# A change to a kernel

A Trainium2 kernel in raw Bass. Each change is traced through the code before it is run; then its result is given, and at the end why.

## The inputs

From the reference program:

~~~python
D_MODEL = 1024
BATCH = 1
SEQ = 256
DEPTH = 2
CHUNK = 64
N_MIXERS = 2
D_FF = 256 * ((8 * D_MODEL // 3 + 255) // 256)
RMS_EPS = 1e-6
L2_EPS = 1e-6
SC_WIDTH = 3
GDN_HEAD_DIM = 128
GDN_K_HEADS = D_MODEL // 128
GDN_V_HEADS = 2 * GDN_K_HEADS
GDN_KEY_DIM = GDN_K_HEADS * GDN_HEAD_DIM
GDN_VAL_DIM = GDN_V_HEADS * GDN_HEAD_DIM
GDN_CONV_WIDTH = 4
GDN_CONV_DIM = 2 * GDN_KEY_DIM + GDN_VAL_DIM
GDN_IN_DIM = GDN_CONV_DIM + GDN_VAL_DIM + 2 * GDN_V_HEADS
N_SC_LAYERS = (DEPTH + 1) // 2
N_GDN_LAYERS = DEPTH // 2
N_NORMS = 6
DEPTH_2 = 1
NSA_HEADS = 8
NSA_KV_HEADS = 2
NSA_HEAD_DIM = 64
NSA_GROUP = NSA_HEADS // NSA_KV_HEADS
NSA_WIDTH = NSA_HEADS * NSA_HEAD_DIM
CMP_BLOCK = 32
CMP_STRIDE = 16
SLC_BLOCK = 64
SLC_TOPK = 16
WINDOW = 512
Q_BLOCK = 128
FORCE_SCORE = 1e4
NEG_INF = -1e30
RWKV_HEADS = 8
RWKV_HEAD_DIM = 64
RWKV_WIDTH = RWKV_HEADS * RWKV_HEAD_DIM
DECAY_RANK = 64
ICLR_RANK = 64
VRES_RANK = 32
GATE_RANK = 128
LNX_EPS = 1e-5 * RWKV_HEAD_DIM
EPS = 1e-6
def setup_inputs(seed=0):
    out = dict(first_inputs(seed))
    for name, value in second_inputs(seed + 1).items():
        if name != "x":
            out[name + "_2"] = value
    return out
def setup_inputs(seed=0):
    import zlib
    import numpy as np
    out = dict(_drawn_inputs(seed))
    spreads = {}
    factors = {'gdn_dt_bias': 53.976,
     'gdn_norm_w': 4.634,
     'qk_gain_2': 8.0,
     'cmp_pe_2': 7.28,
     'rwkv_w_up_2': 4.495,
     'rwkv_k_k_2': 34.162,
     'rwkv_k_a_2': 3.441,
     'rwkv_ln_w_2': 3.864,
     'rwkv_ln_b_2': 23.71,
     'gdn_a_log': 8.0}
    for name, (base, spread) in spreads.items():
        noise = np.random.default_rng([zlib.crc32(name.encode()), seed]).standard_normal(out[name].shape)
        drawn = base * np.exp(spread * noise) if base else spread * noise
        out[name] = __import__('jax').numpy.asarray(drawn.astype(out[name].dtype))
    for name, factor in factors.items():
        out[name] = (out[name] * factor).astype(out[name].dtype)
    return out
~~~

## The kernel

This version passes the check below. Parts that the changes do not touch are left out, as marked.

~~~python
from contextlib import ExitStack
import numpy as np
import concourse.bass as bass
from concourse import mybir
F32 = mybir.dt.float32
F32R = mybir.dt.float32r
ALU = mybir.AluOpType
ACT = mybir.ActivationFunctionType
AX = mybir.AxisListType
P = 128
SEQ = 256
TB = SEQ // P
# ... lines 13 to 155 left out
def build(nc, ins, out, stages):
# ... lines 157 to 184 left out
    with ctx:
# ... lines 186 to 239 left out
        aux = [ctx.enter_context(nc.psum_tensor(f"aux{i}", [P, GW], F32)) for i in range(2)]
# ... lines 241 to 259 left out
        xh_ready = sem("xh_ready")
        xl_ready = sem("xl_ready")
# ... lines 262 to 287 left out
        place, earlier, count = [], [], [0] * 4
# ... lines 289 to 317 left out
        def load(sp, t):
            gi, k0, kn = tiles[t]
            n = width[gi]
            _, w, cols, piece, _ = groups[gi]
            if t >= RAWS:
                wait_used(sp, t - RAWS)
            dst = raw[t % RAWS][:, 0:kn * n].rearrange("p (k n) -> p k n", k=kn)
            if groups[gi][0].startswith("mix_pn"):
                for h in range(2):
                    src = w[h * 256 + k0 * 64:h * 256 + (k0 + kn) * 64, cols[0]:cols[0] + n].rearrange("(k p) c -> p k c", p=64)
                    sp.dma_start(dst[h * 64:(h + 1) * 64], src).then_inc(landed[t % RAWS], 16)
                return
            rows = w.rearrange("(k p) c -> p k c", p=P)[:, k0:k0 + kn, :]
            for h in range(2):
                if len(cols) == 2:
                    sp.dma_start(dst[:, :, h * piece:(h + 1) * piece], rows[:, :, cols[h]:cols[h] + piece]).then_inc(landed[t % RAWS], 16)
                else:
                    ks = slice(h * kn // 2, (h + 1) * kn // 2)
                    sp.dma_start(dst[:, ks, :], rows[:, ks, cols[0]:cols[0] + n]).then_inc(landed[t % RAWS], 16)
        split = dict(high=0, low=0)
        def high_to(act, last):
            while split["high"] <= min(last, len(tiles) - 1):
                t = split["high"]
                gi, _, kn = tiles[t]
                n = kn * width[gi]
                act.wait_ge(landed[t % RAWS], 32 * (t // RAWS + 1))
                if t >= HIGHS:
                    wait_used(act, t - HIGHS)
                nc.scalar.activation(high[t % HIGHS][:, 0:n], raw[t % RAWS][:, 0:n], ACT.Copy).then_inc(high_ready, 1)
                split["high"] += 1
        def low_to(dve, last):
            while split["low"] <= min(last, len(tiles) - 1):
                t = split["low"]
                gi, _, kn = tiles[t]
                n = kn * width[gi]
                dve.wait_ge(high_ready, t + 1)
                nc.vector.tensor_tensor(low[t % RAWS][:, 0:n], raw[t % RAWS][:, 0:n],
                                high[t % HIGHS][:, 0:n].bitcast(F32), ALU.subtract).then_inc(low_ready, 1)
                split["low"] += 1
        def stream_act(act, gi):
            high_to(act, tiles_of[gi][-1] + AHEAD)
        def stream_dve(dve, gi):
            low_to(dve, tiles_of[gi][-1] + AHEAD)
        def tile_products(pe, t, tb, xa, xb, before=None):
            gi, k0, kn = tiles[t]
            n, k = width[gi], groups[gi][4]
            if tb == 0:
                pe.wait_ge(low_ready, t + 1)
            if k0 == 0 and earlier[gi][tb]:
                pe.wait_ge(left(gi, tb), earlier[gi][tb])
            o = at_acc(gi, tb)[:, 0:n]
            for kk in range(kn):
                if before is not None:
                    before(k0 + kk, tb)
                wh = high[t % HIGHS][:, kk * n:(kk + 1) * n]
                wl = low[t % RAWS][:, kk * n:(kk + 1) * n]
                a, b = (x(k0 + kk, tb) if callable(x) else x[:, k0 + kk, tb * P:(tb + 1) * P] for x in (xa, xb))
                nc.tensor.matmul(o, a, wh, start=(k0 + kk == 0), stop=False)
                nc.tensor.matmul(o, a, wl, start=False, stop=False)
                mm = nc.tensor.matmul(o, b, wh, start=False, stop=(k0 + kk == k - 1))
            if k0 + kn == k:
                mm.then_inc(acc_ready[tb], 1)
            elif tb == 1:
                mm.then_inc(used, 1)
        def products(pe, gi, xa, xb, before=None, at_=None, then=None, at2=None, then2=None):
            for i, t in enumerate(tiles_of[gi]):
                if then is not None and i == at_:
                    then()
                if then2 is not None and i == at2:
                    then2()
                for tb in range(TB):
                    tile_products(pe, t, tb, xa, xb, before)
        def first_products(pe, s):
            before = wait_x(pe, s)
            ts = tiles_of[s.head]
            for tb in range(TB):
                for i, t in enumerate(ts):
                    if tb == 0 and i == len(ts) - 1:
                        turn_x(pe, s, 1, 0)
                    tile_products(pe, t, tb, xh, xl, before)
                if tb == 0:
                    turn_x(pe, s, 1, 1)
        def tail_of(gi):
            ts = sorted(tiles_of[gi] + tiles_of[gi + 1])
            n = 4 if groups[gi][0] in half_first else 5
            return ts[:-n], ts[-n:]
        def last_products(pe, gi, s, xa, xb, before=None, then={}, skip=0):
            body, tail = tail_of(gi)
            for i, t in enumerate(body):
                if i < skip:
                    continue
                if i in then:
                    then[i]()
                for tb in range(TB):
                    tile_products(pe, t, tb, xa, xb, before)
            for t in tail:
                tile_products(pe, t, 0, xa, xb, before)
            for i, t in enumerate(tail):
                if s is not None and i >= len(tail) - 2:
                    turn_x(pe, s, 0, i - len(tail) + 2)
                tile_products(pe, t, 1, xa, xb, before)
        def free_unit(pe, u):
            if u >= 2:
                pe.wait_ge(tr_free[u % 2], u // 2)
        def keep_clock(pe, count, bank=aux[1]):
            for _ in range(count):
                nc.tensor.matmul(bank[:, 0:P], ident[:, :], ones[:, :], start=True, stop=True)
        def turn_x(pe, s, tb, h):
            u = s.norm_unit + 2 * tb + h
            free_unit(pe, u)
            if s.n:
                pe.wait_ge(res_ready, 4 * (s.n - 1) + 2 * tb + h + 1)
            else:
                pe.wait_ge(res_in[tb][h], 16)
            for i in range(4):
                mm = nc.tensor.transpose(tr[u % 2][:, i * P:(i + 1) * P], res[:, tb, (4 * h + i) * P:(4 * h + i + 1) * P], ident[:, :])
            mm.then_inc(tr_ready, 1)
        def x_high(act, s, tb, hs=range(2)):
            for h in hs:
                u = s.norm_unit + 2 * tb + h
                act.wait_ge(tr_ready, u + 1)
                for i in range(4):
                    ch = 4 * h + i
                    nc.scalar.activation(xh[:, ch, tb * P:(tb + 1) * P], tr[u % 2][:, i * P:(i + 1) * P], ACT.Copy,
                                         scale=s.g0(ch)).then_inc(xh_ready, 1)
# ... lines 443 to 451 stand in the diff
        def wait_x(pe, s):
            def before(k, tb):
                h, i = k // 4, k % 4
                u = s.norm_unit + 2 * tb + h
                if i < 3:
                    pe.wait_ge(xl_ready, 12 * s.n + 3 * (2 * tb + h) + i + 1)
                else:
                    pe.wait_ge(tr_free[u % 2], u // 2 + 1)
            return before
        def rms_act(act, s, tb):
            if s.n == 0:
                for h in range(2):
                    act.wait_ge(res_in[tb][h], 16)
            nc.scalar.activation(work[:, tb, :], res[:, tb, :], ACT.Square, scale=1.0 / 32,
                                 accum_out=pss[:, tb:tb + 1]).then_inc(pre_sq, 1)
        def rms_dve(dve, s, tb):
            dve.wait_ge(pre_sq, TB * s.n + tb + 1)
            nc.vector.tensor_scalar(pms[:, tb:tb + 1], pss[:, tb:tb + 1], EPS, None, ALU.add).then_inc(pre_ms, 1)
        def rms_pool(pool, s):
            for tb in range(TB):
                pool.wait_ge(pre_ms, TB * s.n + tb + 1)
                nc.gpsimd.tensor_tensor(prs[:, tb:tb + 1], pms[:, tb:tb + 1], mhalf[:, 0:1],
                                        ALU.pow).then_inc(pre_rstd, 1)
        def rms_known(eng, s):
            eng.wait_ge(pre_rstd, TB * (s.n + 1))
        def branch_square(act, s, c, tb):
            act.wait_ge(acc_ready[tb], s.out + c + 1)
            nc.scalar.activation(prod[c][tb][:, :], at_acc(s.out + c, tb)[:, :], ACT.Square, scale=D ** -0.5 / s.factor,
                                 accum_out=ssq[:, tb, c:c + 1]).then_inc(post_sq[tb], 1)
        def branch_copy(act, s, c, tb):
            act.wait_ge(acc_ready[tb], s.out + c + 1)
            nc.scalar.activation(work[:, tb, c * GW:(c + 1) * GW], at_acc(s.out + c, tb)[:, :],
                                 ACT.Copy).then_inc(left(s.out + c, tb), 1)
        def branch_gain(dve, s, c, tb):
            dve.wait_ge(post_sq[tb], 2 * s.norm + c + 1)
            dve.wait_ge(gain_in[s.norm % 2], 16 * (s.norm // 2 + 1))
            nc.vector.tensor_tensor(work[:, tb, c * GW:(c + 1) * GW], at_acc(s.out + c, tb)[:, :],
                                    gain[s.norm % 2][:, c * GW:(c + 1) * GW], ALU.mult).then_inc(left(s.out + c, tb), 1)
        def branch_add(dve, s, tb):
            if s.norm is not None:
                dve.wait_ge(post_sq[tb], 2 * s.norm + 2)
                nc.vector.tensor_scalar(msq[:, tb:tb + 1], ssq[:, tb, 1:2], ssq[:, tb, 0:1], EPS / s.factor ** 2,
                                        ALU.add, ALU.add).then_inc(post_ms, 1)
                if s.half_first:
                    branch_gain(dve, s, 0, tb)
                branch_gain(dve, s, 1, tb)
                dve.wait_ge(post_rstd, TB * s.norm + tb + 1)
            for c in range(2):
                if s.last:
                    dve.wait_ge(acc_ready[tb], s.out + c + 1)
                    h = res[:, tb, c * GW:(c + 1) * GW]
                    nc.vector.tensor_tensor(h, h, at_acc(s.out + c, tb)[:, :], ALU.add).then_inc(res_ready, 1)
                    continue
                wait_left(dve, s.out + c, tb)
                h, w = res[:, tb, c * GW:(c + 1) * GW], work[:, tb, c * GW:(c + 1) * GW]
                if s.norm is not None:
                    x = nc.vector.scalar_tensor_tensor(h, w, rstd[:, tb:tb + 1], h, ALU.mult, ALU.add)
                else:
                    x = nc.vector.tensor_tensor(h, h, w, ALU.add)
                x.then_inc(res_ready, 1)
        def branch_pool(pool, s):
            for tb in range(TB):
                pool.wait_ge(post_ms, TB * s.norm + tb + 1)
                nc.gpsimd.tensor_tensor(rstd[:, tb:tb + 1], msq[:, tb:tb + 1], mhalf[:, 0:1], ALU.pow).then_inc(post_rstd, 1)
        def between_act(act, s, nxt):
            body, tail = tail_of(s.out)
            if s.last:
                high_to(act, tail[-1])
                return
            one = branch_square if s.norm is not None else branch_copy
            if not s.half_first:
                high_to(act, tiles_of[s.out][-1] + AHEAD)
                for tb in range(TB):
                    one(act, s, 0, tb)
            high_to(act, tail[-1] + HIGHS - len(tail))
            if s.half_first:
                one(act, s, 0, 0)
            one(act, s, 1, 0)
            if nxt is not None:
                high_to(act, tail[-1] + HIGHS - len(tail) + 2)
                x_high(act, nxt, 0)
                high_to(act, tail[-1] + HIGHS - len(tail) + 3)
# ... lines 534 to 536 left out
            if nxt is not None:
                high_to(act, tail[-1] + HIGHS - 1)
# ... lines 539 to 541 left out
        def between_dve(dve, s, nxt):
            body, tail = tail_of(s.out)
            if not s.half_first:
                low_to(dve, tiles_of[s.out][-1] + AHEAD)
# ... lines 546 to 548 left out
            low_to(dve, tail[-1] + HIGHS - len(tail))
            branch_add(dve, s, 0)
            if nxt is not None:
                low_to(dve, tail[-1] + HIGHS - len(tail) + 2)
                x_low(dve, nxt, 0)
                low_to(dve, tail[-1] + HIGHS - len(tail) + 3)
            branch_add(dve, s, 1)
            if nxt is not None:
                low_to(dve, tail[-1] + HIGHS - 1)
# ... lines 558 to 565 left out
        def gain_sp(sp, n, vector):
            if n:
                sp.wait_ge(res_ready, 4 * n)
            sp.dma_start(gain[n % 2][:, :], vector.partition_broadcast(P)).then_inc(gain_in[n % 2], 16)
# ... lines 570 to 598 left out
        class Ffn:
# ... lines 600 to 612 left out
            def sp(self, sp):
                gain_sp(sp, self.norm, self.gain)
# ... lines 615 to 627 left out
            def act(self, act, nxt):
# ... lines 629 to 636 left out
                high_to(act, tiles_of[self.out][1] + AHEAD)
                hidden_high(act, FG - 1, self.unit + FG - 1)
                between_act(act, self, nxt)
            def dve(self, dve, nxt):
# ... lines 641 to 646 left out
                low_to(dve, tiles_of[self.out][1] + AHEAD)
# ... lines 648 to 651 left out
        class ShortConv:
# ... lines 653 to 665 left out
            def sp(self, sp):
                gain_sp(sp, self.norm, ins["norm_g"][0, 3, :])
# ... lines 668 to 706 left out
            def act(self, act, nxt):
# ... lines 708 to 717 left out
                for g in range(2):
                    gi = self.b + g
                    if g:
                        high_to(act, tiles_of[gi][1] + AHEAD)
# ... lines 722 to 730 left out
                high_to(act, tiles_of[self.out][1] + AHEAD)
# ... lines 732 to 755 left out
            def dve(self, dve, nxt):
# ... lines 757 to 764 left out
                low_to(dve, tiles_of[self.b + 1][1] + AHEAD)
# ... lines 766 to 770 left out
                low_to(dve, tiles_of[self.out][1] + AHEAD)
# ... lines 772 to 873 left out
        class GatedDelta:
# ... lines 875 to 1022 left out
            def sp(self, sp):
                gain_sp(sp, self.norm, ins["norm_g"][1, 3, :])
            def small_sp(self, sp):
                if self.norm:
                    sp.wait_ge(res_ready, 4 * self.norm)
                sp.dma_start(self.s_alog[:, :], ins["gdn_a_log"][0].partition_broadcast(P)).then_inc(self.g_small_in, 16)
                sp.dma_start(self.s_dtb[:, :], ins["gdn_dt_bias"][0].partition_broadcast(P)).then_inc(self.g_small_in, 16)
# ... lines 1030 to 1296 left out
            def act(self, act, nxt):
                rms_known(act, self)
                for g in range(4):
# ... lines 1300 to 1305 left out
                    high_to(act, tiles_of[gi][1] + AHEAD)
# ... lines 1307 to 1351 left out
                for h in range(2):
                    high_to(act, body[9 + h] + AHEAD)
                    self.turn_act(act, 3, h)
                between_act(act, self, nxt)
            def dve(self, dve, nxt):
                rms_known(dve, self)
                for g in range(4):
# ... lines 1359 to 1361 left out
                    low_to(dve, tiles_of[self.qk_groups[g]][1] + AHEAD)
# ... lines 1363 to 1397 left out
                for h in range(2):
                    low_to(dve, body[9 + h] + AHEAD)
# ... lines 1400 to 1440 left out
            def fill_act(self, act):
                for i, gi in enumerate(self.v + self.z):
                    for t in tiles_of[gi]:
                        high_to(act, t + AHEAD)
# ... lines 1445 to 1458 left out
                for t in body[:8]:
                    high_to(act, t + AHEAD)
                    yield
                    yield
            def fill_dve(self, dve):
                body, _ = tail_of(self.out)
                for t in [t for gi in self.v + self.z for t in tiles_of[gi]] + body[:8]:
                    low_to(dve, t + AHEAD)
# ... lines 1467 to 1851 left out
        class Mixer:
# ... lines 1853 to 1946 left out
            def sp(self, sp):
                pass
            def w1_sp(self, sp):
                if self.post:
                    sp.wait_ge(res_ready, 4 * (self.post - 1))
                for c in range(2):
                    for a in range(2):
                        sp.dma_start(self.w1[64 * a:64 * a + 64, c], ins["cmp_w1_2"][0, c].rearrange("(l two) d e -> two d l e", two=2)[a]).then_inc(self.w1_in, 16)
            def small_sp(self, sp):
                if self.post:
                    sp.wait_ge(res_ready, 4 * self.post)
                n = self.small_in
                sp.dma_start(self.w2[0:64], ins["cmp_w2_2"][0].rearrange("c e f -> e c f")).then_inc(n, 16)
                sp.dma_start(self.wua[0:64, :], ins["rwkv_w_up_2"][0]).then_inc(n, 16)
                sp.dma_start(self.wua[64:128, :], ins["rwkv_a_up_2"][0]).then_inc(n, 16)
                sp.dma_start(self.gup[:, :], ins["rwkv_g_up_2"][0]).then_inc(n, 16)
# ... lines 1963 to 2002 left out
            def fill_act(self, act):
                for i, (gi, _) in enumerate(self.rw):
                    for t in tiles_of[gi]:
                        high_to(act, t + AHEAD)
# ... lines 2007 to 2014 left out
                for g in range(4):
                    gi = self.merge + g
                    for t in tiles_of[gi]:
                        high_to(act, t + AHEAD)
# ... lines 2019 to 2024 left out
                for gi in (self.pn, self.pn + 1):
                    for t in tiles_of[gi]:
                        high_to(act, t + AHEAD)
                        yield
                        yield
            def fill_dve(self, dve):
                for gi in [g for g, _ in self.rw] + [self.merge + g for g in range(4)]:
                    for t in tiles_of[gi]:
                        low_to(dve, t + AHEAD)
                        yield
                        yield
                for j in range(2):
                    gi = self.pn + j
                    for t in tiles_of[gi]:
                        low_to(dve, t + AHEAD)
# ... lines 2040 to 2103 left out
            def act(self, act, nxt):
# ... lines 2105 to 2120 left out
                high_to(act, tiles_of[self.kvg][1] + AHEAD)
# ... lines 2122 to 2148 left out
                high_to(act, tiles_of[self.pr + 1][0] + AHEAD)
                y_high(0)
                y_high(1)
                high_to(act, tiles_of[self.out][1] + AHEAD)
# ... lines 2153 to 2161 left out
            def dve(self, dve, nxt):
# ... lines 2163 to 2189 left out
                low_to(dve, tiles_of[self.kvg][1] + AHEAD)
# ... lines 2191 to 2231 left out
                low_to(dve, tiles_of[self.pr][0] + AHEAD)
# ... lines 2233 to 2242 left out
                low_to(dve, tiles_of[self.out][1] + AHEAD)
# ... lines 2244 to 3054 left out
        class ConvFfn:
# ... lines 3056 to 3071 left out
            def sp(self, sp):
# ... lines 3073 to 3144 left out
            def act(self, act, nxt):
# ... lines 3146 to 3148 left out
                    if g:
                        self.tap2_act(act, g - 1)
                    self.to_prod(act, g)
                    if g:
                        self.silu_act(act, g - 1)
                        self.high_act(act, g - 1)
                high_to(act, tiles_of[self.out][1] + AHEAD)
                self.tap2_act(act, FG - 1)
                self.silu_act(act, FG - 1)
                self.high_act(act, FG - 1)
                between_act(act, self, nxt)
            def dve(self, dve, nxt):
                rms_known(dve, self)
                for g in range(FG):
                    stream_dve(dve, self.up + g)
                    if g:
                        self.taps_dve(dve, g - 1)
                low_to(dve, tiles_of[self.out][1] + AHEAD)
                self.taps_dve(dve, FG - 1)
                between_dve(dve, self, nxt)
            def pool(self, pool, nxt):
                for g in range(FG):
                    self.y_pool(pool, g)
                    self.low_pool(pool, g)
                between_pool(pool, self, nxt)
        order = []
        for i in range(2):
            if f"ffn{i}0" in stages:
                order.append(Ffn(f"ffn{i}0", g1(i, 0), ins["norm_g"][i, 1, :]))
            if i == 0 and "sc" in stages:
                order.append(ShortConv())
            if i == 1 and "gdn" in stages:
                order.append(GatedDelta())
            if f"ffn{i}1" in stages:
                order.append(Ffn(f"ffn{i}1", g1(i, 4), ins["norm_g"][i, 5, :]))
        CONSTS = 3 + 3 + 2 + 6 + 1
        if "mix" in stages:
            order.append(Mixer())
        if "ffn2" in stages:
            order.append(ConvFfn())
        assert nc.sbuf_usable_end >= nc.sbuf_base
        block = ctx.enter_context(nc.Block())
        follow = list(zip(order, order[1:] + [None]))
        for s_, nxt in follow:
            s_.last = nxt is None
        def rows_start(eng, b, sem_):
            r = 0
            for _, rows, n in vec_rows[b]:
                for c in range(P // rows.shape[1]):
                    eng.dma_start(stage_rows[b][r:r + n, c * rows.shape[1]:(c + 1) * rows.shape[1]], rows).then_inc(sem_, 16)
                r += n
        def x_start(eng, tb):
            for h in range(2):
                eng.dma_start(res[:, tb, h * GW:(h + 1) * GW], ins["x"][0, tb * P:(tb + 1) * P, h * GW:(h + 1) * GW]).then_inc(res_in[tb][h], 16)
        def rows_count(parts):
            return 16 * sum(P // x[1].shape[1] for b in parts for x in vec_rows[b])
        def vec_turn(pe, b):
            n = sum(x[2] for x in vec_rows[b])
            nc.tensor.transpose(aux[b // 4][:, b % 4 * P:b % 4 * P + n], stage_rows[b][0:n, :], ident[0:n, 0:n]).then_inc(vec_tr, 1)
        def vec_copy(act, b):
            n = sum(x[2] for x in vec_rows[b])
            nc.scalar.activation(vec[:, b * P:b * P + n], aux[b // 4][:, b % 4 * P:b % 4 * P + n], ACT.Copy).then_inc(vec_ready, 1)
        def rest_of_vec_pe(pe):
            pe.wait_ge(rows_in[1], rows_count(range(1, 5)))
            for b in range(1, 5):
                vec_turn(pe, b)
        def rest_of_vec_act(act):
            act.wait_ge(vec_tr, 5)
            for b in range(1, 5):
                vec_copy(act, b)
        small = {}
        for s_ in order:
            small.setdefault(tiles_of[s_.head + 3 if s_.head + 3 < len(groups) else s_.head][0], []).append(s_.sp)
        for s_ in order:
            if isinstance(s_, (GatedDelta, Mixer)):
                small[tiles_of[s_.head + 3][0]].append(s_.small_sp)
        for s_, nxt in follow:
            if isinstance(nxt, Mixer):
                small.setdefault(tiles_of[s_.head + 4][0], []).append(nxt.w1_sp)
        @block.sync
# ... lines 3229 to 3242 stand in the diff
                    sp.dma_start(out[0, tb * P:(tb + 1) * P, c * GW:(c + 1) * GW],
                                 res[:, tb, c * GW:(c + 1) * GW]).then_inc(stored, 16)
            sp.wait_ge(stored, 64)
        @block.gpsimd
        def _(pool):
            pool.memset(ident[:, :], 0.0).then_inc(ident_zero, 1)
            pool.wait_ge(ident_zero, 1)
            pool.affine_select(out=ident[:, :], in_=ident[:, :], compare_op=ALU.not_equal, fill=1.0, base=0,
                               pattern=[[-1, P]], channel_multiplier=1).then_inc(ident_ready, 1)
            pool.memset(mhalf[:, :], -0.5).then_inc(consts, 1)
            pool.memset(ones[:, :], 1.0).then_inc(consts, 1)
            pool.memset(minus1[:, :], -1.0).then_inc(consts, 1)
            pool.memset(upto[:, :], 1.0).then_inc(ident_zero, 1)
            pool.memset(beyond[:, :], 1.0).then_inc(ident_zero, 1)
            pool.memset(lvfull, 1.0).then_inc(ident_zero, 1)
            pool.wait_ge(consts, 3)
            pool.wait_ge(ident_ready, 1)
            pool.tensor_tensor(eye[:, :], ident[:, 0:64], ident[:, 64:128], ALU.add).then_inc(consts, 1)
            pool.affine_select(out=lohi[:, 0:1], in_=ones[:, 0:1], compare_op=ALU.is_ge, fill=0.0, base=63, pattern=[[0, 1]],
                               channel_multiplier=-1).then_inc(consts, 1)
            pool.affine_select(out=lohi[:, 1:2], in_=ones[:, 0:1], compare_op=ALU.is_ge, fill=0.0, base=-64, pattern=[[0, 1]],
                               channel_multiplier=1).then_inc(consts, 1)
            pool.wait_ge(ident_zero, 4)
            pool.affine_select(out=upto[:, :], in_=upto[:, :], compare_op=ALU.is_ge, fill=0.0, base=0,
                               pattern=[[1, P]], channel_multiplier=-1).then_inc(consts, 1)
            pool.affine_select(out=beyond[:, :], in_=beyond[:, :], compare_op=ALU.is_gt, fill=0.0, base=0,
                               pattern=[[-1, P]], channel_multiplier=1).then_inc(consts, 1)
            for l in range(6):
                b = 1 << l
                m = lvfull[:, l, :].rearrange("p (n b) -> p n b", b=b)
                pool.affine_select(out=m, in_=m, compare_op=ALU.is_ge, fill=0.0, base=0,
                                   pattern=[[-2 * b, 64 // b], [0, b]], channel_multiplier=1).then_inc(ident_zero, 1)
                pool.wait_ge(ident_zero, 5 + l)
                pool.affine_select(out=m, in_=m, compare_op=ALU.is_ge, fill=0.0, base=b - 1,
                                   pattern=[[2 * b, 64 // b], [0, b]], channel_multiplier=-1).then_inc(consts, 1)
            pool.wait_ge(consts, CONSTS - 1)
            pool.tensor_tensor(lvmask[:, :, :], lvfull[:, :, 0:32], lvfull[:, :, 32:64], ALU.add).then_inc(consts, 1)
            pool.wait_ge(consts, CONSTS)
            rms_pool(pool, order[0])
            for s_, nxt in follow:
                s_.pool(pool, nxt)
# ... lines 3284 to 3294 stand in the diff
            for tb in range(TB):
                rms_act(act, order[0], tb)
            act.wait_ge(consts, CONSTS)
            for s_, nxt in follow:
# ... lines 3299 to 3307 stand in the diff
            for tb in range(TB):
                rms_dve(dve, order[0], tb)
            dve.wait_ge(consts, CONSTS)
            for s_, nxt in follow:
                s_.dve(dve, nxt)
        @block.tensor
        def _(pe):
            pe.wait_ge(ident_ready, 1)
            pe.wait_ge(consts, 2)
            keep_clock(pe, 8)
            pe.wait_ge(rows_in[0], rows_count([0]))
# ... lines 3319 to 3325 stand in the diff
          "gdn_conv_w", "gdn_a_log", "gdn_dt_bias", "gdn_norm_w", "gdn_w_out", "norm_mix_2", "norm_ffn_2",
          "w_in_2", "qk_gain_2", "cmp_pe_2", "cmp_w1_2", "cmp_w2_2", "rwkv_mu_2", "rwkv_w0_2", "rwkv_w_up_2",
          "rwkv_a0_2", "rwkv_a_up_2", "rwkv_g_up_2", "rwkv_k_k_2", "rwkv_k_a_2", "rwkv_r_k_2", "rwkv_ln_w_2",
          "rwkv_ln_b_2", "proj_nsa_2", "proj_rwkv_2", "w_out_2", "ffn_up_2", "ffn_conv_2", "ffn_down_2"]
STAGES = ["ffn00", "sc", "ffn01", "ffn10", "gdn", "ffn11", "mix", "ffn2"]
def kernel(**inputs):
    import concourse.bacc as bacc
    from concourse.bass_utils import run_bass_kernel_spmd
    nc = bacc.Bacc("TRN2", target_bir_lowering=False, num_devices=1)
    arrays, ins = {}, {}
    for name in _NAMES:
        a = np.ascontiguousarray(inputs[name])
        arrays[f"in_{name}"] = a
        ins[name] = nc.dram_tensor(f"in_{name}", a.shape, mybir.dt.from_np(a.dtype), kind="ExternalInput").ap()
    out = nc.dram_tensor("out", (1, SEQ, D), F32, kind="ExternalOutput").ap()
    build(nc, ins, out, STAGES)
    r = run_bass_kernel_spmd(nc, [arrays], core_ids=[0])
    return r.results[0]["out"]
~~~

## The check

Each version is built for the chip and then run in the instruction-level simulator with its race detector on. The run must end, and the outputs must be finite and agree with the reference within bounds. A version can fail by a data race, a semaphore race, a deadlock, NaN or inf, wrong values, a read of memory that it has not written, or a refusal by the build. The simulator fills memory that was never written with NaN and refuses most reads of bytes that still belong to an earlier tile.

## Change 1, to the kernel above

~~~diff
--- before.py
+++ after.py
@@ -443,9 +443,12 @@
         def x_low(dve, s, tb, hs=range(2)):
             for h in hs:
                 u = s.norm_unit + 2 * tb + h
-                dve.wait_ge(xh_ready, 16 * s.n + 4 * (2 * tb + h) + 4)
+                if s.n:
+                    dve.wait_ge(xh_ready, 16 * s.n + 4 * (2 * tb + h) + 4)
                 for i in range(4):
                     ch = 4 * h + i
+                    if s.n == 0:
+                        dve.wait_ge(xh_ready, 4 * (2 * tb + h) + i + 1)
                     x = nc.vector.scalar_tensor_tensor(xl[:, ch, tb * P:(tb + 1) * P], tr[u % 2][:, i * P:(i + 1) * P],
                                                        s.g0(ch), xh[:, ch, tb * P:(tb + 1) * P].bitcast(F32), ALU.mult, ALU.subtract)
                     x.then_inc(xl_ready if i < 3 else tr_free[u % 2], 1)
@@ -3229,14 +3232,15 @@
         def _(sp):
             rows_start(sp, 0, rows_in[0])
             for t in range(len(tiles)):
-                if t == 3:
+                if t == 5:
                     x_start(sp, 1)
                 if t == 7:
                     for b in range(1, 5):
                         rows_start(sp, b, rows_in[1])
                 for f in small.get(t, []):
                     f(sp)
-                load(sp, t)
+                if t != 2:
+                    load(sp, t)
             for tb in range(TB):
                 for c in range(2):
                     sp.wait_ge(res_ready, 4 * (len(order) - 1) + 2 * tb + c + 1)
@@ -3284,11 +3288,13 @@
         @block.scalar
         def _(act):
             x_start(act, 0)
+            load(act, 2)
+            high_to(act, 0)
             act.wait_ge(vec_tr, 1)
             vec_copy(act, 0)
             act.wait_ge(vec_ready, 1)
             x_high(act, order[0], 0, (0,))
-            high_to(act, 0)
+            high_to(act, 2)
             x_high(act, order[0], 0, (1,))
             high_to(act, 4)
             x_high(act, order[0], 1)
@@ -3299,9 +3305,10 @@
                 s_.act(act, nxt)
         @block.vector
         def _(dve):
+            low_to(dve, 0)
             dve.wait_ge(vec_ready, 1)
             x_low(dve, order[0], 0, (0,))
-            low_to(dve, 0)
+            low_to(dve, 2)
             x_low(dve, order[0], 0, (1,))
             low_to(dve, 4)
             x_low(dve, order[0], 1)
@@ -3319,7 +3326,6 @@
             vec_turn(pe, 0)
             for h in range(2):
                 turn_x(pe, order[0], 0, h)
-            keep_clock(pe, 8)
             for s_, nxt in follow:
                 s_.pe(pe, nxt)
 _NAMES = ["x", "norm_g", "ffn_w_gate_up", "ffn_w_down", "sc_w_in", "sc_conv_w", "sc_w_out", "gdn_w_in",
~~~

### Trace

1. The hunks in order.
 - `x_low`: for `s.n == 0`, one wait on `xh_ready` for four becomes a wait per chunk. It touches `xh`, `xl`, `tr[u % 2]`, `tr_free` and `xl_ready`.
 - Sync: `x_start(sp, 1)` moves from t = 3 to t = 5, and tile 2's load is skipped. It touches `res`, `res_in[1]`, `raw[2 % RAWS]` and `landed[2 % RAWS]`.
 - Scalar: adds `load(act, 2)`, moves `high_to(act, 0)` ahead of the `vec_tr` wait, and places `high_to(act, 2)` between the two x halves.
 - Vector: moves `low_to(dve, 0)` ahead of the `vec_ready` wait, and places `low_to(dve, 2)` between the x halves.
 - Tensor: removes the second `keep_clock(pe, 8)`, which wrote `aux[1]`.

2. Semaphore values in `x_low`. Can a chunk be read before its `xh` exists? `x_high` posts one `xh_ready` per chunk, in order tb, h, i. For tb 0, h 0 the waits are 1, 2, 3, 4. For tb 0, h 1 they are 5 to 8. For tb 1, h 1 they are 13 to 16. Value 4(2tb+h)+i+1 is exactly the completion of ACTIVATE i of that unit, and only those ACTIVATEs increment it on the printed lines. The `xh` read is therefore ordered. For `s.n = 1` the old wait remains, beginning at 16+0+4 = 20.

3. The other input of that instruction is `tr[u % 2][:, i * P:(i + 1) * P]`, in PSUM. What does ScalarE do at that time? Take u = 0. ScalarE runs four ACTIVATEs with input `tr[u % 2][:, i * P:(i + 1) * P]`. After chunk 0 it posts 1 and continues with columns 128 to 255, with no wait between chunks. VectorE is released by `dve.wait_ge(xh_ready, 1)` and reads columns 0 to 127. Nothing orders VectorE's chunk 0 against ScalarE's chunk 1.

4. Do these columns lie in different banks? Four chunks of 128 fp32 take 4 × 512 = 2048 bytes. The declaration of `tr` is left out. `turn_x` writes all four chunks as `tr[u % 2][:, i * P:(i + 1) * P]`, columns 0 to 511 of one tensor; 2048 bytes is one PSUM bank per partition if the tensor begins on a bank. A bank-sized tensor is what `aux` is, `[P, GW]`, with GW = 512 since two GW columns cover the model width of 1024. Both reads cover 128 partitions, so every quadrant is shared.

5. Is read against read harmless? The Trainium skill's PSUM page says two engines on the same bank and quadrant at once raise a collision, ScalarE reads with VectorE reads included, and disjoint columns do not help; colliding readers mostly get wrong data. The old line `16 * s.n + 4 * (2 * tb + h) + 4` let VectorE into the bank only after ScalarE's fourth ACTIVATE of the unit. The new waits of i+1 open it for i = 0, 1, 2. The next unit's ScalarE reads use the other `tr`, so the exposure is within one unit.

6. Do the moved low passes hide the overlap? For tb 0, h 0, VectorE first runs `low_to(dve, 0)`, which waits only for `high_ready` 1, posted before `vec_copy`. VectorE may or may not be idle when chunk 0 ends. Timing may separate some units, but no semaphore does. For tb 1 the ScalarE stream of eight ACTIVATEs follows `high_to(act, 4)` while VectorE follows `low_to(dve, 4)`; the same lack of order holds there.

7. Tile 2 loaded by ScalarE. Is `landed[2 % RAWS]` met by mixed increments? `load(act, 2)` issues two DMAs of +16, and `high_to` waits for 32. The next user of the slot is tile 2 + RAWS on sync, after `wait_used(sp, 2)`. Tile 2's products on PE wait for `low_ready` 3, which follows `high_ready` 3, which follows the wait for 32. The body of `wait_used` is left out; if it waits for tile 2's use as named, the later increments are ordered. The destination bytes are the ones sync would have written, and a plain load from the scalar queue is an allowed HWDGE form.

8. Can `x_start(sp, 1)` at t = 5 close a cycle? It would if a load of t ≤ 4 waited for tile 0's use, since `used` is posted at tb = 1 and tb 1 needs `res_in[1]`. The passing scalar stream already runs `high_to(act, 4)` before `x_high(act, order[0], 1)`; it would need tile 0 freed by tb 1 if RAWS or HIGHS were 4 or less. Both are thus at least 5, and loads 0 to 4 do not wait. The `small` entries there start at group `head + 3`, and the first one's `gain_sp` with n = 0 has no wait. No cycle.

9. Early `high_to(act, 0)`: it waits for `landed[0]` at 32, from sync's tile 0, which depends on nothing from ScalarE. VectorE's early `low_to` waits for `high_ready` 1 and reads neither `vec` nor `xh`. Both sides still keep tile order 0, 1, 2, 3, 4, and `vec_ready` still precedes the first read of `s.g0(ch)` on each engine.

10. Removed `keep_clock`: its matmuls carried no increment and no wait, and wrote `aux[1]` with start and stop. `vec_turn` for b = 4 writes its own columns of `aux[1]` before they are copied. The first `keep_clock` stays. Nothing printed reads the removed result.

11. Weighing: loads, counts, start order and the removed matmuls close. What stays open is ScalarE and VectorE reading one `tr` bank with no semaphore between them, in the first stage's units. It is met early, and depends on overlap in time and on the bank check counting two reads. The forecast is a PSUM bank conflict; a pass remains possible if only accesses with a write are checked, since the bytes read are ordered.

Verdict before the run: it fails with a data race (chance of passing: 42 in 100).

### Result

The version failed with a data race.

~~~text
PsumBankConflict: PSUM bank conflict (core 0): DVE READ(tr0) and the earlier Activation READ(tr0) both use PSUM bank 4, partitions 0-31, and nothing orders them: the earlier instruction is Activation instruction #10 and engine DVE is only synchronized with Activation instructions through #7.
Prior Instruction I-2004 : ACT Activation out=[dt.float32r@xh_set+768:[[2048, 128], [1, 128]]] in=[dt.float32@tr0_set+384:[[512, 128], [1, 128]], 0, dt.float32@vec_set+3:[[640, 128], [1, 1]], 0] func=ActivationFunctionType.Copy  update:S[xh_ready]++1
Current Instruction I-4835 : DVE TensorScalarPtr wait:S[xh_ready]>=1 out=[dt.float32r@xl_set:[[2048, 128], [1, 128]]] in=[dt.float32@tr0_set:[[512, 128], [1, 128]], dt.float32@vec_set:[[640, 128], [1, 1]], dt.float32@xh_set:[[2048, 128], [1, 128]]] op0=AluOpType.mult reverse0=False op1=AluOpType.subtract reverse1=False apply_transpose=False is_tensor_scalar_addr=False is_scalar_tensor_tensor=True is_tensor_tensor_scan=False negate_second_output=False  update:S[xl_ready]++1
~~~

## Trying a fix

Step 3 found it, with steps 4 and 5: `xh_ready>=1` covers Activation instruction #7, chunk 0, while #10, chunk 3 at `tr0_set+384`, still reads bank 4. One repair is to hold VectorE until the unit's fourth ACTIVATE; splitting the wait per chunk alone does not order the two engines' reads of the bank.

~~~diff
--- before.py
+++ after.py
@@ -444,10 +444,7 @@
             for h in hs:
                 u = s.norm_unit + 2 * tb + h
-                if s.n:
-                    dve.wait_ge(xh_ready, 16 * s.n + 4 * (2 * tb + h) + 4)
+                dve.wait_ge(xh_ready, 16 * s.n + 4 * (2 * tb + h) + 4)
                 for i in range(4):
                     ch = 4 * h + i
-                    if s.n == 0:
-                        dve.wait_ge(xh_ready, 4 * (2 * tb + h) + i + 1)
                     x = nc.vector.scalar_tensor_tensor(xl[:, ch, tb * P:(tb + 1) * P], tr[u % 2][:, i * P:(i + 1) * P],
                                                        s.g0(ch), xh[:, ch, tb * P:(tb + 1) * P].bitcast(F32), ALU.mult, ALU.subtract)
~~~

For the first stage the waits become 4, 8, 12 and 16, each after the last ScalarE read of its unit, so both `tr` tensors are handed over whole. ScalarE needs nothing from VectorE inside a unit, so no cycle appears. The rest of the change stays: tile 2 on the scalar queue, the early passes, the later `x_start`, the removed `keep_clock`. The risk left is a fault hidden there, mainly in the left-out `wait_used`; the traced counts make it small. Chance of passing: 90 in 100.

The patched version passed the check.

The pass confirms that one wait for the unit's fourth `xh_ready` increment closes the reported conflict; the patched version was not run on a chip. The patch cures the fault with no more order than the shared bank needs. It gives up the per-chunk overlap of `x_low` with `x_high`, and keeps the other hunks, none of which a run tested alone. The forecast leaned on the left-out `wait_used`.

## Why change 1 failed

The Trainium skill's PSUM page gives the rule: two engines on one bank and quadrant at once collide, reads against reads included, disjoint columns too. Before the change, the single wait for four increments kept VectorE out until ScalarE's last read of the unit. By that page, if the two reads overlap in time on a chip, the error is raised and readers mostly get wrong data; not run on a chip.

The trace in hindsight. The forecast of a failure was right, and steps 3 to 5 decided it. Step 4 inferred the size of `tr` from `aux`, since its declaration is left out; the message's row step of 512 and bank 4 bear it out. Steps 7 and 8 leaned on the left-out `wait_used` and ring depths. The result settles step 11's doubt whether two reads count as a conflict: they do. Step 11 also made the failure depend on overlap in time; the message rests on missing order alone ("nothing orders them"), so the check does not need the timing that step 6 weighed. Overlap decides only whether a chip meets the collision. The patched version keeps the tile 2 load on ScalarE, the moved `x_start`, the early `high_to` and `low_to` and the removed `keep_clock`, so together they pass the check in the simulator.

To carry over. When a wait for a whole group is split into a wait per chunk, check whether the chunks share a PSUM bank and quadrant that the signalling engine is still reading or writing: ordering the bytes is not enough, since accesses by different engines to one bank and quadrant at the same time collide, two reads included.
